# A change to a kernel

A Trainium2 kernel in raw Bass. Each change is traced through the code before it is run; then its result is given, and at the end why.

## The inputs

From the reference program:

~~~python
D_MODEL = 1024
BATCH = 1
SEQ = 256
DEPTH = 2
N_META = 16
LRU_WIDTH = D_MODEL
LRU_HEADS = 4
LRU_BLOCK = LRU_WIDTH // LRU_HEADS
LRU_C = 8.0
CONV_WIDTH = 4
GDN_HEADS = 8
GDN_HEAD_DIM = 128
GDN_WIDTH = GDN_HEADS * GDN_HEAD_DIM
GDN_CHUNK = 64
AB_SPLITS = (LRU_WIDTH, 2 * LRU_WIDTH, 2 * LRU_WIDTH + 3 * GDN_WIDTH,
             2 * LRU_WIDTH + 4 * GDN_WIDTH, 2 * LRU_WIDTH + 4 * GDN_WIDTH + GDN_HEADS)
AB_IN_COLS = 2 * LRU_WIDTH + 4 * GDN_WIDTH + 2 * GDN_HEADS
AB_MIX_WIDTH = LRU_WIDTH + GDN_WIDTH
S5_GROUP = 16
S5_STATE = 64
S5_GROUPS = D_MODEL // S5_GROUP
N_EXPERTS = 64
TOP_K = 8
N_GROUPS = 8
TOPK_GROUPS = 4
EXPERT_FF = 256
SHARED_FF = 256
ROUTED_SCALE = 2.5
ALPHA = (2.0 * DEPTH) ** 0.25
BETA = (8.0 * DEPTH) ** -0.25
N_EVEN = (DEPTH + 1) // 2
N_ODD = DEPTH // 2
LN_EPS = 1e-5
NORM_EPS = 1e-6
kernel_name = 'hybrid_rglru_gdn_s5_moe_deepnorm'
~~~

The reference program's inputs, by name, type and shape:

~~~text
x: float32 [1, 256, 1024]
meta_tokens: float32 [16, 1024]
ab_w_in: float32 [1, 1024, 6160]
ab_conv_w: float32 [1, 4, 1024]
ab_conv_b: float32 [1, 1024]
lru_w_r: float32 [1, 4, 256, 256]
lru_b_r: float32 [1, 1024]
lru_w_i: float32 [1, 4, 256, 256]
lru_b_i: float32 [1, 1024]
lru_lambda: float32 [1, 1024]
gdn_conv_w: float32 [1, 4, 3072]
gdn_a_log: float32 [1, 8]
gdn_dt_bias: float32 [1, 8]
gdn_norm_w: float32 [1, 128]
ab_w_out: float32 [1, 2048, 1024]
s5_lambda_re: float32 [1, 64, 64]
s5_lambda_im: float32 [1, 64, 64]
s5_log_dt: float32 [1, 64]
s5_b_re: float32 [1, 64, 64, 16]
s5_b_im: float32 [1, 64, 64, 16]
s5_c_re: float32 [1, 64, 16, 64]
s5_c_im: float32 [1, 64, 16, 64]
s5_d: float32 [1, 1024]
s5_w_out: float32 [1, 1024, 2048]
moe_w_router: float32 [2, 1024, 64]
moe_router_bias: float32 [2, 64]
moe_w_gate: float32 [2, 64, 1024, 256]
moe_w_up: float32 [2, 64, 1024, 256]
moe_w_down: float32 [2, 64, 256, 1024]
moe_shared_w_gate: float32 [2, 1024, 256]
moe_shared_w_up: float32 [2, 1024, 256]
moe_shared_w_down: float32 [2, 256, 1024]
ln_mix_g: float32 [2, 1024]
ln_mix_b: float32 [2, 1024]
ln_ffn_g: float32 [2, 1024]
ln_ffn_b: float32 [2, 1024]
~~~

## The kernel

This version passes the check below. Parts that the changes do not touch are left out, as marked.

~~~python
import math
from contextlib import ExitStack
import numpy as np
import concourse.bass as bass
from concourse import mybir
ALU = mybir.AluOpType
ACT = mybir.ActivationFunctionType
AX_X = mybir.AxisListType.X
F32 = mybir.dt.float32
I32 = mybir.dt.int32
U32 = mybir.dt.uint32
P = 128
# ... lines 13 to 15 left out
T = META + SEQ
DC = D // P
DEPTH = 2
# ... lines 19 to 27 left out
CHUNKS = ((0, META), (META, P), (META + P, P))
LEVELS = 6
HALF = P // 2
# ... lines 31 to 36 left out
E = 64
# ... lines 38 to 40 left out
AHEAD = 3
# ... lines 42 to 50 left out
WIDTHS = (2, 2, 4, 4) + 14 * (2,) + (4,) + 5 * (2,) + (4, 2, 4)
STARTS = [sum(WIDTHS[:i]) for i in range(len(WIDTHS))]
UNITS = [range(j, j + n) for j, n in zip(STARTS, WIDTHS)]
PAIR_RANKS = sum(n for n in WIDTHS if n == 2)
def first_rank(i):
    same = sum(n for n in WIDTHS[:i] if n == WIDTHS[i])
# ... lines 57 to 73 left out
def times_loaded(layer, j, among=range(E)):
    same = [n for n in among if SLOT_OF[n] == SLOT_OF[j]]
# ... lines 76 to 97 left out
        self.eng, self.sem, self.n = eng, sem, 0
# ... lines 99 to 102 left out
class Signals:
# ... lines 104 to 107 left out
    def __call__(self, name):
        self.held.append(self.nc.alloc_semaphore(self.prefix + name, num=self.numbers[len(self.held)]))
# ... lines 110 to 120 left out
    odd, even, both = free[:ODD_STAGE], free[ODD_STAGE:-EXCHANGE], free[-EXCHANGE:]
# ... lines 122 to 140 left out
        mm = pe.matmul(out, lru_w[:, g, m // 2, q, (m % 2) * P:(m % 2 + 1) * P], mem["xa"][:, 2 * (m // 2) + q, :],
                       start=(q == 0), stop=(q == 1))
# ... lines 143 to 145 left out
def in_projection(nc, k, ctx, mem):
# ... lines 147 to 154 left out
    with ExitStack() as inner:
        sem = inner.enter_context(Signals(nc, mem["numbers"]["odd"]))
        upper, low = mem["upper"], mem["route_consts"]
        ps, sums = mem["bank"][0:4], mem["bank"][4:6]
        sq = inner.enter_context(nc.sbuf_tensor("qk_squares", [P, 4, T], F32))
        root = inner.enter_context(nc.sbuf_tensor("qk_roots", [P, T], F32))
        small = inner.enter_context(nc.sbuf_tensor("decay_scratch", [BD_ROWS, 5, T], F32))
# ... lines 162 to 168 left out
        decayed, rows_out, rows_in = sem("decays_done"), sem("head_rows_stored"), sem("head_rows_spread")
        squared, summed, rooted, normed = sem("qk_squared"), sem("qk_summed"), sem("qk_rooted"), sem("qk_normed")
# ... lines 171 to 202 left out
        with nc.Block(no_gpsimd_drain=True) as block:
# ... lines 204 to 322 left out
            def _(act):
# ... lines 324 to 331 left out
                for n in range(N + 2):
# ... lines 333 to 335 left out
                    if n < N:
                        m, src = IN_ORDER[n], ps[place(n) % 4][:, 0:T]
                        act.wait_ge(proj_done, place(n) + 1)
                        if n in conv_at:
                            tap = CONV - 1
                            if m < 24:
                                act.activation(qkv[:, m, :], src, ACT.Identity,
                                               scale=conv_w[:, m, tap:tap + 1]).then_inc(started, 1)
                            else:
                                act.activation(xa[:, m - 32, :], src, ACT.Identity,
                                               scale=conv_w[:, m - 8, tap:tap + 1], bias=conv_b[:, m - 32:m - 31]).then_inc(started, 1)
# ... lines 347 to 358 left out
                    if n in (10, 18, 26, 34):
# ... lines 360 to 364 left out
                        act.activation(root[:], sums[g % 2][:, 0:T], ACT.Sqrt, scale=float(P) if q else 1.0,
                                       bias=eps[:, q:q + 1]).then_inc(rooted, 1)
# ... lines 367 to 401 left out
            def _(dve):
# ... lines 403 to 433 left out
                for cs, n in enumerate(conv_at):
# ... lines 435 to 454 left out
                    if n in norms_at:
                        g = norms_at.index(n)
                        dve.wait_ge(rows_in, norms_in[g])
                        normal = qkv[:, 4 * g:4 * g + 4, :]
                        dve.tensor_tensor(normal, normal, norms[g], ALU.mult).then_inc(normed, 1)
                    if n in (40, 44):
                        half = slice(n - 40, n - 36)
                        dve.wait_ge(normed, 2)
                        dve.wait_ge(rows_in, beta_in)
                        dve.tensor_tensor(kb_o[:, half], kb_o[:, half], keys[:, half], ALU.mult)
                dve.wait_ge(rows_in, decays_in)
def group_mixers(nc, k, ctx, mem):
    qkv, xa, y, ring = mem["qkv"], mem["xa"], mem["y"], mem["dense"]
    ident, ident2, offmask, causal = mem["ident"], mem["ident2"], mem["offmask"], mem["causal"]
    keys, queries, values = qkv[:, 0:8, :], qkv[:, 8:16, :], qkv[:, 16:24, :]
    gb, kb = mem["gb"], mem["kb_o"]
    JOIN, AHEAD = LEVELS, 6
    SETS = [(1, 0, 4), (1, 4, 4), (2, 0, 4), (2, 4, 4), (0, 0, 8)]
    with ExitStack() as inner:
        sem = inner.enter_context(Signals(nc, mem["numbers"]["even"]))
        sb = lambda name, shape: inner.enter_context(nc.sbuf_tensor(name, shape, F32))
        bank = mem["bank"]
# ... lines 477 to 496 left out
        S = flat_values[:, 0:HEADS * P].rearrange("p (h d) -> p h d", h=HEADS)
# ... lines 498 to 522 left out
        masked = [w for w in work if w[0] < LEVELS]
        width = lambda s: HALF if s < 4 else META
        heads = lambda s: SETS[s][2]
        halves = (slice(0, HALF), slice(HALF, P))
# ... lines 527 to 534 left out
        with nc.Block(no_gpsimd_drain=True) as block:
            @block.sync
            def _(sp):
# ... lines 538 to 548 left out
                for name in EXPERT_CONSTS:
                    sp.dma_start(mem[name][:], k[name]).then_inc(mem["expert_consts"], 16)
# ... lines 551 to 560 left out
            def _(pe):
# ... lines 562 to 573 left out
                for i in range(12):
                    cc, q, half = i // 4, i // 2 % 2, i % 2
                    t0, n = CHUNKS[cc]
# ... lines 577 to 582 left out
                for s, (cc, h0, nh) in enumerate(SETS):
                    t0, n = CHUNKS[cc]
# ... lines 585 to 644 left out
                def solve_rhs(i):
                    cc, half = rec[i]
                    t0, n = CHUNKS[cc]
# ... lines 648 to 656 left out
                def new_values(i):
                    cc, half = rec[i]
                    t0, n = CHUNKS[cc]
# ... lines 660 to 671 left out
                def outputs(i):
                    cc, half = rec[i]
                    t0, n = CHUNKS[cc]
# ... lines 675 to 779 left out
            def _(act):
                for i in range(16):
                    act.wait_ge(*((mem["gates_ahead"], i + 1) if i < GATES_AHEAD else (s_lg, i - GATES_AHEAD + 1)))
                    act.activation(gates[:, i, :], lru_gate_bank(mem, i), ACT.Tanh, scale=0.5,
                                   bias=mem["lru_b"][:, i:i + 1]).then_inc(s_gate, 1)
# ... lines 785 to 797 left out
                for c in range(DC):
                    act.wait_ge(s_u, c + 1)
                    act.activation(lru_t[:, c, :], gates[:, c, :], ACT.Tanh, scale=c8[:, c:c + 1],
                                   bias=c8[:, c:c + 1]).then_inc(s_th, 1)
                act.wait_ge(s_th, DC)
                for c in range(DC):
                    act.activation(gates[:, c, :], gates[:, c, :], ACT.Exp, scale=c8[:, c:c + 1],
                                   bias=c8[:, c:c + 1]).then_inc(s_th, 1)
                act.wait_ge(s_th, 2 * DC)
                act.wait_ge(s_kk, 2 * len(SETS))
                def values_in(i):
# ... lines 809 to 814 left out
                    act.copy(vn[0:n, half, :], bank[value_bank(i)][0:n, :]).then_inc(s_vnc, 1)
                def roots(i):
# ... lines 817 to 824 left out
                    act.activation(o_rt[0:n, cc, hs], o_sq[0:n, cc, hs], ACT.Sqrt, scale=1.0 / P,
                                   bias=mem["eps"][0:n, 0:1]).then_inc(s_rt, 1)
                def state_in(i):
                    act.wait_ge(s_s, i + 1)
                    act.copy(S[:, 4 * i:4 * i + 4, :], bank[6 + i][:].rearrange("p (h d) -> p h d", h=4)).then_inc(s_sc, 1)
                for i, (lv, s) in enumerate(work):
# ... lines 831 to 839 left out
                    act.copy(T1[rows, i % 2, cols], bank[i % 2][rows, cols]).then_inc(s_t1c, 1)
# ... lines 841 to 843 left out
                    if i % 3 == 0 and 0 < i <= 3 * DC:
                        c = i // 3 - 1
                        act.wait_ge(s_m, c + 1)
                        act.activation(lru_t[:, c, :], lru_t[:, c, :], ACT.Sqrt, scale=-0.25).then_inc(s_sqrt, 1)
# ... lines 848 to 890 left out
            def _(dve):
# ... lines 892 to 905 left out
                for s, (cc, h0, nh) in enumerate(SETS):
                    t0, n = CHUNKS[cc]
# ... lines 908 to 918 left out
                for i in range(12):
                    cc, q, half = i // 4, i // 2 % 2, i % 2
                    t0, n = CHUNKS[cc]
# ... lines 922 to 1022 left out
                def gate_rows(i):
                    cc, half = rec[i]
                    t0, n = CHUNKS[cc]
# ... lines 1026 to 1091 left out
EXPERT_CONSTS = ("sort_par", "unit_first", "spread_pos", "slot_id", "tok", "pair_base")
# ... lines 1093 to 1111 left out
def layer_norm(mem, sem, sb):
    hN, acc, ones, ln, eps = mem["hT"], mem["acc"], mem["ones"], mem["ln_par"], mem["eps"]
    sums, sqs = mem["bank"][0:2]
    sq, mean, rstd = sb("ln_sq", [P, DC, T]), sb("ln_mean", [P, T]), sb("ln_rstd", [P, T])
    meaned, centred, squared, sq_summed, logged, rooted, scaled, out = (sem(f"ln_{n}") for n in (
# ... lines 1117 to 1122 left out
    def scalar(act):
        for c in range(DC):
            act.wait_ge(centred, c + 1)
            act.activation(sq[:, c, :], hN[:, c, :], ACT.Square).then_inc(squared, 1)
        act.wait_ge(sq_summed, 1)
        act.activation(rstd[:], sqs[:, 0:T], ACT.Ln, scale=1.0 / D, bias=eps[:, 2:3]).then_inc(logged, 1)
        act.wait_ge(logged, 1)
        act.activation(rstd[:], rstd[:], ACT.Exp, scale=-0.5).then_inc(rooted, 1)
        for c in range(DC):
            gain, shift = (ln[:, (2 + i) * DC + c:(2 + i) * DC + c + 1] for i in range(2))
            act.wait_ge(scaled, c + 1)
            act.activation(hN[:, c, :], hN[:, c, :], ACT.Identity, scale=gain, bias=shift).then_inc(out, 1)
    def vector(dve):
        dve.tensor_scalar(mean[:], sums[:, 0:T], 1.0 / D, None, ALU.mult).then_inc(meaned, 1)
        dve.wait_ge(meaned, 1)
        for c in range(DC):
            dve.tensor_tensor(hN[:, c, :], acc[:, c, :], mean[:], ALU.subtract).then_inc(centred, 1)
        dve.wait_ge(rooted, 1)
        for c in range(DC):
            dve.tensor_tensor(hN[:, c, :], hN[:, c, :], rstd[:], ALU.mult).then_inc(scaled, 1)
# ... lines 1143 to 1145 left out
def expert_exchange(nc, mem, layer, held):
    W = T - first_token(layer)
    sem = held.enter_context(Signals(nc, mem["numbers"]["exchange"], f"x{layer}_", layer == DEPTH - 1))
    sb = lambda name, shape, dt=F32: held.enter_context(nc.sbuf_tensor(f"x{layer}_{name}", shape, dt))
    ex = {"xg": sb("xg", [P, 2, D]), "selw": sb("selw", [P, AHEAD, P]), "gsb": sb("gsb", [P, 2, W]), "hit": sb("hit", [P, W]),
          "sg": sb("sg", [P, 4, W]), "idf": sb("idf", [P, 1]), "idx": sb("idx", [P, 4, 1], I32)}
    for name in ("xg_zero", "going", "unit_selected", "rows_broadcast", "gates_in", "scatter_ready", "index_summed",
                 "index_ready"):
        ex[name] = sem(name)
# ... lines 1155 to 1158 left out
        mem["gate_up_5"] = sb("gate_up_5", [P, GATE_UP])
# ... lines 1160 to 1162 left out
def shared_half(pe, mem, ex, hN, bank, j, cs=range(DC)):
    q, m = divmod(j, FC)
    W, w_gu = hN.shape[-1], shared_weights(mem)[0]
    for c in cs:
        mm = pe.matmul(bank[:, 0:W], w_gu[:, c, q * FF + m * P:q * FF + (m + 1) * P], hN[:, c, :],
                       start=(c == 0), stop=(c == DC - 1))
    if cs[-1] == DC - 1:
        mm.then_inc(ex["sh_gu"], 1)
# ... lines 1171 to 1178 left out
def is_wide(i):
    return int(len(UNITS[i]) == 4)
def select_unit(dve, mem, ex, i, shift):
    dve.tensor_scalar(ex["selw"][:, i % AHEAD, :], mem["spread_pos"][:, is_wide(i), :], shift, None,
                      ALU.is_equal).then_inc(ex["unit_selected"], 1)
def spread_unit(pe, mem, ex, i, banks, W):
    pe.wait_ge(ex["unit_selected"], i + 1)
    selw, pg = ex["selw"][:, i % AHEAD, :], mem["pg"]
    pe.matmul(banks[0][:, 0:W], selw[0:E], pg[0:E, 0:W], start=True, stop=True)
    pe.matmul(banks[1][:, 0:W], selw[E:], pg[E:, 0:W], start=True, stop=True).then_inc(ex["rows_broadcast"], 1)
def gates_in(act, ex, i, banks, W):
    act.wait_ge(ex["rows_broadcast"], i + 1)
    if i >= 2:
        act.wait_ge(ex["scatter_ready"], i - 1)
    act.copy(ex["gsb"][:, i % 2], banks[1][:, 0:W]).then_inc(ex["gates_in"], 1)
def place_unit(dve, mem, ex, i, banks, W):
    scatter_unit(dve, mem, ex, i, banks, W)
    locate_unit(dve, mem, ex, i, banks, W)
def scatter_unit(dve, mem, ex, i, banks, W):
    dve.wait_ge(ex["gates_in"], i + 1)
    mine = mem["slot_id"][:, is_wide(i):is_wide(i) + 1]
    dve.scalar_tensor_tensor(out=ex["sg"][:, i % 4, :], in0=banks[0][:, 0:W], scalar=mine, in1=ex["gsb"][:, i % 2],
                             op0=ALU.is_equal, op1=ALU.mult).then_inc(ex["scatter_ready"], 1)
def locate_unit(dve, mem, ex, i, banks, W):
    dve.wait_ge(ex["rows_broadcast"], i + 1)
    mine = mem["slot_id"][:, is_wide(i):is_wide(i) + 1]
    if i > 0:
        dve.wait_ge(ex["index_ready"], i)
    dve.scalar_tensor_tensor(out=ex["hit"][:], in0=banks[0][:, 0:W], scalar=mine, in1=mem["tok"][:, 0:W],
                             op0=ALU.is_equal, op1=ALU.mult, accum_out=ex["idf"][:]).then_inc(ex["index_summed"], 1)
    dve.wait_ge(ex["index_summed"], i + 1)
    if i >= 4:
        dve.wait_ge(ex["gathered"][i % 2], 16 * ((i - 4) // 2 + 1))
    dve.tensor_scalar_add(ex["idx"][:, i % 4, :], ex["idf"][:], OUTSIDE).then_inc(ex["index_ready"], 1)
def gather(pool, mem, ex, i):
    pool.wait_ge(ex["index_ready"], i + 1)
    pool.sem_inc(ex["going"], 1)
    pool.indirect_dma_start(
        out=ex["xg"][:, i % 2, :], out_offset=None, in_=mem["rows_dram"],
        in_offset=bass.IndirectOffsetOnAxis(ap=ex["idx"][:, i % 4, :], axis=0),
        bounds_check=T - 1, oob_is_err=False).then_inc(ex["gathered"][i % 2], 16)
def norm_and_route(nc, k, mem, layer, ex):
    first, tiles = first_token(layer), token_tiles(layer)
    W, NT = T - first, len(tiles)
    hN, ident, pg, ones, ln, eps = mem["hT"][:, :, first:], mem["ident"], mem["pg"], mem["ones"], mem["ln_par"], mem["eps"]
    with ExitStack() as inner:
# ... lines 1225 to 1231 stand in the diff
        key_ps, sort_ps = bank[5], bank[3]
        sq, mean, rstd = mem["acc"][:, :, 0:W], sb("mean", [P, W]), sb("rstd", [P, W])
        rows = rows_of(mem["acc"], 2)
        tail = sb("rows_tail", [META, D]) if NT > 2 else None
        row_tile = lambda tt: rows[:, tt, :] if tt < 2 else tail[:]
# ... lines 1237 to 1244 stand in the diff
        m8 = sb("m8", [P, NT * GROUPS, 8])
        gs, g8, gm = (sb(n, [P, NT, GROUPS]) for n in ("gs", "g8", "gm"))
        t8, ws = sb("t8", [P, NT, 8]), sb("ws", [P, NT])
        maskT = sb("maskT", [E, W])
        cm, key, rank, extra = (sb(n, [E, 1]) for n in ("cm", "key", "rank", "extra"))
        keys, above, at_rank = (sb(n, [E, E]) for n in ("keys", "above", "at_rank"))
        row, rank2 = sb("row", [1, E]), sb("rank2", [P, 1])
        sort = mem["sort_par"]
        key_off, number, ranks, twice, extras = (sort[:, a:b] for a, b in (
            (0, 1), (1, 2), (2, 2 + E), (2 + E, 2 + E + P), (2 + E + P, 2 + 2 * E + P)))
        ahead, warm = halves_ahead(layer), sb("warm", [1, 1])
        loaded, gu_ready = mem["router_loaded"], mem["shared_gate_up_ready"]
        meaned, centred, squared, sq_summed, sd_ready, rooted, scaled, out = (sem(n) for n in (
            "meaned", "centred", "squared", "sq_summed", "deviation", "rooted", "scaled", "normed"))
        weighed, biased, bias_in, logits, logit_in, scored = (sem(n) for n in (
            "weights_scaled", "bias_summed", "bias_in", "logits_summed", "logits_scaled", "scored"))
        score_turned, rows_t, rows_c, stored = sem("scores_turned"), sem("rows_turned"), sem("rows_copied"), mem["rows_stored"]
        step_s, selected, gated, ranked, masked, placed = (sem(n) for n in (
            "step", "selected", "gated", "ranked", "mask_in", "placed"))
# ... lines 1264 to 1269 stand in the diff
            @block.sync
            def _(sp):
                load_shared_down(sp, k, mem, layer)
                sp.wait_ge(asked, layer + 1)
                sp.wait_ge(ordered, 1)
                load_expert(sp, k, mem, layer, FIXED)
            @block.gpsimd
            def _(pool):
                pool.memset(ex["xg"][:], 0.0).then_inc(ex["xg_zero"], 1)
# ... lines 1279 to 1284 stand in the diff
                pool.wait_ge(stored, 16 * sum(len(token_tiles(la)) for la in range(layer + 1)))
                pool.wait_ge(ex["xg_zero"], 1)
                for i in range(2):
                    gather(pool, mem, ex, i)
                    pool.sem_inc(asked, 1)
            @block.tensor
# ... lines 1291 to 1297 stand in the diff
                    mm = pe.matmul(sqs[:, 0:W], ones[:], sq[:, c, :], start=(c == 0), stop=(c == DC - 1))
# ... lines 1299 to 1313 stand in the diff
                    pe.wait_ge(out, 4 * half + 4)
                    if i == 3:
                        pe.wait_ge(bias_in, 1)
                    elif i >= 4:
                        pe.wait_ge(rows_c, i - 3)
                    for c in range(4):
                        mm = pe.transpose(row_ps[i][0:n, c * P:(c + 1) * P], hN[:, 4 * half + c, t0:t0 + n], ident[:])
                    mm.then_inc(rows_t, 1)
                for i in range(2 * NT):
# ... lines 1323 to 1360 stand in the diff
                    act.activation(sq[:, c, :], hN[:, c, :], ACT.Square).then_inc(squared, 1)
# ... lines 1362 to 1384 stand in the diff
            def _(dve):
                step = Chain(dve, step_s)
                link = step.done
                dve.tensor_scalar(mean[:], sums[:, 0:W], 1.0 / D, None, ALU.mult).then_inc(meaned, 1)
                dve.wait_ge(meaned, 1)
                for c in range(DC):
# ... lines 1391 to 1409 stand in the diff
                    ins = dve.max(out=m8[:, i, :], in_=bi[:, i // GROUPS, (i % GROUPS) * 8:(i % GROUPS + 1) * 8])
                link(ins)
                gsf = gs[:].rearrange("p t g -> p (t g)")
                link(dve.tensor_tensor(gsf, m8[:, :, 0], m8[:, :, 1], ALU.add))
                for tt in range(NT):
                    ins = dve.max(out=g8[:, tt, :], in_=gs[:, tt, :])
                link(ins)
                link(dve.memset(g8[:, :, TOP_GROUPS:], 3e30))
                for tt in range(NT):
                    ins = dve.match_replace(out=gm[:, tt, :], in_to_replace=g8[:, tt, :], in_values=gs[:, tt, :],
                                            imm_value=-3e30)
# ... lines 1421 to 1423 left out
                link(dve.scalar_tensor_tensor(out=flat(mb),
                                              in0=gm[:].rearrange("p t g -> p (t g)").unsqueeze(2).broadcast_to(
                                                  [P, NT * GROUPS, 8]),
                                              scalar=-2e30, in1=flat(bi), op0=ALU.mult, op1=ALU.add))
                for tt in range(NT):
                    ins = dve.max(out=t8[:, tt, :], in_=mb[:, tt, :])
                link(ins)
                for tt in range(NT):
                    ins = dve.match_replace(out=mr[:, tt, :], in_to_replace=t8[:, tt, :], in_values=mb[:, tt, :],
                                            imm_value=-3e30)
                link(ins)
                dve.tensor_tensor(sel, mr[:], mb[:], ALU.not_equal).then_inc(selected, 1)
                dve.wait_ge(selected, 1)
                link(dve.tensor_tensor(gt, sc, sel, ALU.mult))
                link(dve.tensor_reduce(ws[:], gt, AX_X, ALU.add))
# ... lines 1439 to 1463 stand in the diff
                for i in range(2):
                    scatter_unit(dve, mem, ex, i, spread_ps[i], W)
                link(dve.tensor_copy(rank2[:], sort_ps[:, 2 * E:2 * E + 1]))
                dve.tensor_scalar(mem["unit_shift"][:], mem["unit_first"][:, 0:len(UNITS)], rank2[:, 0:1], None, ALU.add)
                link(dve.tensor_tensor(row[:], sort_ps[0:1, E:2 * E], extras[0:1], ALU.add))
                link(dve.tensor_reduce(rank2[0:1], row[:], AX_X, ALU.max))
                dve.tensor_copy(mem["count"][:], rank2[0:1]).then_inc(maxed, 1)
                dve.wait_ge(ex["rows_broadcast"], 2)
                link(dve.scalar_tensor_tensor(out=pg[0:E, 0:W], in0=maskT[:], scalar=extra[:, 0:1], in1=pg[0:E, 0:W],
                                              op0=ALU.mult, op1=ALU.add))
                for m in range(ahead - FC):
                    shared_gate(dve, mem, ex, sh_ps, m, W)
def experts(nc, k, mem, layer, ex, out=None):
    acc, ident, pg = mem["acc"], mem["ident"], mem["pg"]
    shift, xg, sg = mem["unit_shift"], ex["xg"], ex["sg"]
    gate_in, idf_ok, gathered = ex["gates_in"], ex["index_summed"], ex["gathered"]
    first, last, N = first_token(layer), layer == DEPTH - 1, len(UNITS)
    W = T - first
    PIECES = 2 * FC if last else DC
    total, out_rows = rows_of(mem["acc"], 2), rows_of(mem["hT"], 2)
    with ExitStack() as inner:
        sem = inner.enter_context(Signals(nc, mem["numbers"]["even"], f"e{layer}_", layer == DEPTH - 1))
        sb = lambda name, shape, dt=F32: inner.enter_context(nc.sbuf_tensor(f"e{layer}_{name}", shape, dt))
        bank = mem["bank"]
        t0b, t1b, gub, atb, y0b, y1b = bank[:6]
        cb = bank[6:] + [y0b, y1b]
        xgT = sb("xgT", [P, 2, DC, P])
        sl, ac, aT, ys = sb("sl", [P, FF]), sb("ac", [P, FF]), sb("aT", [P, FC, P]), view(mem["route_consts"], 0, D)
        gu_ready, dn_ready = mem["gate_up_ready"], mem["down_ready"]
        sh_dn, sh_out = sem("sh_down"), sem("sh_out")
        hN, shared_act = mem["hT"][:, :, first:], mem["shared_act"][:, :, 0:W]
# ... lines 1495 to 1498 left out
        gu, sil, mul, at, ate = sem("gate_up"), sem("silu"), sem("gated_act"), sem("act_turned"), sem("act_in")
        dn, ye0, ye1, cmm, addd = sem("down"), sem("y_in_a"), sem("y_in_b"), sem("combined"), sem("added")
        summed = sem("columns_summed")
        sh_ps, ahead = (None, bank[7], y0b, y1b), halves_ahead(layer)
        spread_to = lambda i: (y0b, y1b) if i < AHEAD else (t0b, t1b)
        def piece(m):
            return slice(m % 2 * P, (m % 2 + 1) * P), m % 2, m // 2, slice(m // 2 * BLOCK, (m // 2 + 1) * BLOCK)
        rounds = more_rounds(k, mem, layer, sem, (addd, PIECES * N), PIECES, piece, dict(
            bank=bank, xg=xg, xgT=xgT, selw=ex["selw"], basew=ex["selw"][:, 1, :], gsb=ex["gsb"], hit=ex["hit"], sg=sg,
            idf=ex["idf"], idx=ex["idx"], sl=sl, ac=ac,
            aT=aT, ys=ys, gu_w=lambda e: gate_up_weights(mem, ROUND_SLOT + e), dn_w=lambda e: down_weights(mem, ROUND_SLOT + e)))
        parts = sb("row_sums", [P, 4]) if last else None
        final = final_norm(k, mem, sem, out, total, out_rows, parts, xg, xgT, addd, PIECES * N) if last else None
        with nc.Block(no_gpsimd_drain=not last) as block:
            @block.sync
            def _(sp):
                def experts_after(i):
                    js = [j for j in LOADS[i] if j != SHARED_NEXT]
                    es = [expert_at(sp, mem, j) for j in js]
                    if js[0] in IN_HALVES:
                        for half, freed in enumerate((gu_low, gu)):
# ... lines 1520 to 1560 left out
            def _(pe):
# ... lines 1562 to 1575 left out
                def gate_up(i, low_done=None):
                    n = P // len(UNITS[i])
                    for j in UNITS[i]:
                        if j in IN_HALVES:
                            pe.wait_ge(mem["gate_up_low_ready"][SLOT_OF[j]], times_loaded(layer, j, IN_HALVES))
                        else:
                            pe.wait_ge(gu_ready[SLOT_OF[j]], times_loaded(layer, j))
# ... lines 1583 to 1586 left out
                    for c in range(DC):
                        if c == DC // 2 and low_done is not None:
                            low_done()
                        for j in UNITS[i] if c == DC // 2 else ():
                            if j in IN_HALVES:
                                pe.wait_ge(gu_ready[SLOT_OF[j]], times_loaded(layer, j))
# ... lines 1593 to 1694 left out
            def _(act):
                def turned_in(i):
# ... lines 1697 to 1699 left out
                    act.copy(xgT[:, i % 2, 0:4, :], t0b[:].rearrange("p (c n) -> p c n", c=4)).then_inc(ev0, 1)
# ... lines 1701 to 1703 left out
                for i in range(N):
# ... lines 1705 to 1715 left out
                    act.copy(aT[:], atb[:, 0:FF].rearrange("p (f n) -> p f n", f=FC)).then_inc(ate, 1)
# ... lines 1717 to 1721 left out
                    act.copy(ys[:, 0:BLOCK], y0b[:]).then_inc(ye0, 1)
# ... lines 1723 to 1726 left out
            def _(dve):
                def select(i):
                    dve.wait_ge(ex["rows_broadcast"], i - AHEAD + 1)
# ... lines 1730 to 1802 left out
def final_norm(k, mem, sem, out, total, out_rows, parts, xg, xgT, addd, done):
    small = mem["unit_shift"]
    neg_mean, var, std, rstd = (small[:, 2 * i:2 * i + 2] for i in range(4))
    affine = mem["dense"][:].rearrange("p i c n -> p (i c n)")[:, 0:2 * D].rearrange("p (i d) -> p i d", i=2)
    centred_rows, squares = xg, xgT[:].rearrange("p i c n -> p i (c n)")
    table_held, affine_in, centre, spread, rooted, scaled, ready, stored = (sem(n) for n in (
# ... lines 1809 to 1821 left out
    def scalar(act):
        act.wait_ge(table_held, 1)
        for tile in range(2):
# ... lines 1825 to 1828 left out
            act.activation(std[:, tile:tile + 1], var[:, tile:tile + 1], ACT.Sqrt, scale=1.0 / D,
                           bias=mem["eps"][:, 2:3]).then_inc(rooted, 1)
    def vector(dve):
# ... lines 1832 to 1836 left out
        for tile in range(2):
            dve.wait_ge(centre, tile + 1)
            dve.scalar_tensor_tensor(out=centred_rows[:, tile, :], in0=total[:, tile, :], scalar=neg_mean[:, tile:tile + 1],
                                     in1=affine[:, 0, :], op0=ALU.add, op1=ALU.mult).then_inc(scaled, 1)
        for tile in range(2):
            dve.wait_ge(rooted, tile + 1)
            dve.reciprocal(rstd[:, tile:tile + 1], std[:, tile:tile + 1]).then_inc(scaled, 1)
            dve.wait_ge(scaled, 3 + tile)
# ... lines 1845 to 1850 left out
def more_rounds(k, mem, layer, sem, main, PIECES, piece, buf):
    acc, ident, pg, base, slot_id, tok = (mem[n] for n in ("acc", "ident", "pg", "pair_base", "slot_id", "tok"))
    bank, xg, xgT, selw, basew, gsb, hit, sg, idf, idx, sl, ac, aT, ys, gu_w, dn_w = (buf[n] for n in (
        "bank", "xg", "xgT", "selw", "basew", "gsb", "hit", "sg", "idf", "idx", "sl", "ac", "aT", "ys", "gu_w", "dn_w"))
    t0b, t1b, gub, atb, y0b, y1b, c0b, c1b = bank
    W, last = T - first_token(layer), layer == DEPTH - 1
    gu_ready, dn_ready, passed = sem("round_gate_up_ready"), sem("round_down_ready"), sem("round_passed")
    round_set, picked, rows_bc, gate_in, placed, indexed, going, gathered = (sem(f"round_{n}") for n in (
        "set", "picked", "rows_broadcast", "gates_in", "placed", "indexed", "gather_going", "gathered"))
    turned, in_a, in_b, gu, silu, mul, at, ate = (sem(f"round_{n}") for n in (
        "turned", "turned_in_a", "turned_in_b", "gate_up", "silu", "gated", "act_turned", "act_in"))
# ... lines 1862 to 1878 left out
    def sync(sp, longest):
        def item(p, n):
            for e in range(2):
                w_gate_up, w_down = expert_slot(mem, ROUND_SLOT + e)
                sp.dma_start(w_gate_up, k["moe_gate_up"][layer, p * 2 + e]).then_inc(gu_ready, 16)
# ... lines 1884 to 1894 left out
    def tensor(pe, longest, summed):
        def item(p, n):
            pe.wait_ge(picked, n)
            pe.matmul(t0b[:, 0:W], selw[0:E, 0, :], pg[0:E, 0:W], start=True, stop=True)
            pe.matmul(t1b[:, 0:W], selw[E:, 0, :], pg[E:, 0:W], start=True, stop=True).then_inc(rows_bc, 1)
# ... lines 1900 to 1907 left out
            pe.wait_ge(gu_ready, n * 32)
# ... lines 1909 to 1944 left out
    def scalar(act, longest, at_end=None):
        def item(p, n):
            act.wait_ge(rows_bc, n)
            act.copy(gsb[:, 0], t1b[:, 0:W]).then_inc(gate_in, 1)
            act.wait_ge(turned, n)
            act.copy(xgT[:, 0, 0:4, :], t0b[:].rearrange("p (c n) -> p c n", c=4)).then_inc(in_a, 1)
# ... lines 1951 to 1953 left out
            act.copy(aT[:], atb[:, 0:FF].rearrange("p (f n) -> p f n", f=FC)).then_inc(ate, 1)
            act.wait_ge(dn, n)
            act.copy(ys[:, 0:BLOCK], y0b[:]).then_inc(y_a, 1)
        over_items(act, longest, item, at_end=at_end)
    def vector(dve, longest, total, parts):
        def new_round(r):
            dve.tensor_scalar_add(pg[0:E, 0:W], pg[0:E, 0:W], -float(SLOTS)).then_inc(round_set, 1)
# ... lines 1961 to 1963 left out
        def item(p, n):
            dve.tensor_scalar(selw[:, 0, :], basew[:], 0.0, None, ALU.is_equal).then_inc(picked, 1)
            dve.wait_ge(gate_in, n)
            dve.tensor_scalar_add(basew[:], basew[:], -2.0).then_inc(placed, 1)
            dve.scalar_tensor_tensor(out=sg[:, 0, :], in0=t0b[:, 0:W], scalar=slot_id[:, 0:1], in1=gsb[:, 0],
                                     op0=ALU.is_equal, op1=ALU.mult).then_inc(placed, 1)
            dve.scalar_tensor_tensor(out=hit[:], in0=t0b[:, 0:W], scalar=slot_id[:, 0:1], in1=tok[:, 0:W],
                                     op0=ALU.is_equal, op1=ALU.mult, accum_out=idf[:]).then_inc(placed, 1)
            dve.wait_ge(placed, n * 3)
# ... lines 1973 to 2033 left out
def s5_sines(act, act_sem, phase_sem, mem):
# ... lines 2035 to 2041 left out
    act.activation(par[:, 6, :], par[:, 3, :], ACT.Sin, scale=0.5).then_inc(act_sem, 1)
# ... lines 2043 to 2202 left out
def s5_mixer(nc, k, mem, ex, buffers):
    hT, ring = mem["hT"], mem["dense"]
    with ExitStack() as outer:
        first = first_token(DEPTH - 1)
        W, FS = T - first, first // STEP
        hN = hT[:, :, first:]
# ... lines 2209 to 2355 left out
        with ExitStack() as inner:
            sem = glu
            mem["experts"] = ex.enter_context(nc.sbuf_tensor("experts1", [P, 4, 3 * D * FF // P], F32))
            ps, sums = mem["bank"][0:4], mem["bank"][4]
# ... lines 2360 to 2420 left out
def trunk(nc, k, out, phases=4):
    with ExitStack() as ctx:
        sb = lambda name, shape, dt=F32: ctx.enter_context(nc.sbuf_tensor(name, shape, dt))
        sem = lambda name: ctx.enter_context(nc.semaphore(name))
        mem = {
            "hT": sb("hT", [P, DC, T]), "dense": sb("dense_ring", [P, 2, DC, BLOCK]),
            "ident": sb("ident", [P, P]), "ones": sb("ones", [P, P]), "eps": sb("eps", [P, 3]),
            "ln_par": sb("ln_par", [P, 8 * DC]), "s5_d": sb("s5_d", [P, DC]),
            "s5_rho": sb("s5_rho", [P, S5_TILES]),
            "consts_loaded": sem("consts_loaded"), "rows_stored": sem("rows_stored"), "expert_consts": sem("expert_consts_loaded"),
# ... lines 2431 to 2459 left out
        with ExitStack() as mix:
            msb = lambda name, shape, dt=F32: mix.enter_context(nc.sbuf_tensor(name, shape, dt))
            mem |= {
# ... lines 2463 to 2470 left out
                "lru_w_ready": mix.enter_context(nc.semaphore("lru_w_ready")),
                "gates_ahead": mix.enter_context(nc.semaphore("lru_gates_ahead")),
# ... lines 2473 to 2479 left out
        ex = ctx.enter_context(ExitStack())
# ... lines 2481 to 2494 left out
def constants():
# ... lines 2496 to 2498 left out
    row, col = i[:, None] % HALF, np.arange(HALF)[None, :]
# ... lines 2500 to 2502 left out
    ex = np.arange(E)
# ... lines 2504 to 2510 left out
    return {
        "ident": np.eye(P, dtype=f), "ident2": np.tile(np.eye(HALF, dtype=f), (2, 1)), "offmask": offmask,
        "causal": np.where(i[None, :] >= i[:, None], 0.0, -1e4).astype(f),
        "eps": np.tile(np.array([[NORM_EPS, NORM_EPS * P, LN_EPS]], f), (P, 1)),
        "after": (t[None, None, :] > tile_tok[:, :, None]).astype(f),
# ... lines 2516 to 2518 left out
        "unit_first": np.concatenate([np.tile(-first, (P, 1)), i[:, None] % E - first[None, 0:2]], axis=1).astype(f),
# ... lines 2520 to 2549 left out
    for layer in range(DEPTH):
# ... lines 2551 to 2598 left out
~~~

## The check

Each version is built for the chip and then run in the instruction-level simulator with its race detector on. The run must end, and the outputs must be finite and agree with the reference within bounds. A version can fail by a data race, a semaphore race, a deadlock, NaN or inf, wrong values, a read of memory that it has not written, or a refusal by the build. The simulator fills memory that was never written with NaN and refuses most reads of bytes that still belong to an earlier tile. The race detector takes semaphore waits and drains, with what follows from them, as order. Queue order serves between TensorE's matmuls and transposes, except in the row-tile case below; on another engine it does not order a compute instruction's write after an earlier compute instruction's read, whatever the distance. It also counts as data races, when nothing orders them, two engines on one PSUM bank and 32-partition quadrant, reads included; two matmuls from different row tiles of one tiling mode into one bank and quadrant; and two Pool instructions in which different Q7 cores both read or both write the same 16 partitions, the cores being counted from each operand's start partition. A wait on an engine's compute instruction covers its earlier compute instructions. Most reads of SBUF or PSUM bytes last written under another tensor's name are refused, padding included.

## Change 1, to the kernel above

~~~diff
--- before.py
+++ after.py
@@ -1225,7 +1225,7 @@
         sem = inner.enter_context(Signals(nc, mem["numbers"]["odd"], f"r{layer}_"))
         sb = lambda name, shape, dt=F32: inner.enter_context(nc.sbuf_tensor(f"r{layer}_{name}", shape, dt))
         bank = mem["bank"]
-        sums, sqs, lg_ps, bias_ps, sc_ps, rank_ps, both_ps = (bank[b] for b in (4, 5, 6, 7, 0, 5, 3))
+        sums, sqs, lg_ps, bias_ps, sc_ps, rank_ps, mask_ps, gate_ps = (bank[b] for b in (4, 5, 6, 7, 0, 5, 3, 4))
         row_ps = [bank[b] for b in (1, 2, 3, 7, 1, 2)]
         sh_ps = [bank[b] for b in (6, 4, 5, 3)]
         spread_ps = ((bank[1], bank[2]), (bank[7], bank[0]))
@@ -1237,8 +1237,8 @@
         wr, rb, after = (mem[n] for n in ("router_w", "router_b", "after"))
         steady = after.rearrange("p a t -> p (a t)")[:, 0:2 * P]
         wg = sb("wg", [P, DC, E]) if layer == DEPTH - 1 else view(mem["gate_up_5"], 0, DC, E)
-        lgT = sb("logits", [E, W]) if layer == DEPTH - 1 else mem["gate_up_5"][0:E, DC * E:DC * E + W]
-        bias = sb("logit_bias", [E, 1])
+        lgT = sb("logits", [P, W]) if layer == DEPTH - 1 else mem["gate_up_5"][:, DC * E:DC * E + W]
+        bias, halves = sb("logit_bias", [1, E]), (slice(0, E), slice(E, 2 * E))
         bi, mb, mr = (sb(n, [P, NT, E]) for n in ("bi", "mb", "mr"))
         sg2 = sb("sel_gates", [P, NT, 2, E])
         sel, gt = sg2[:, :, 0, :], sg2[:, :, 1, :]
@@ -1264,6 +1264,7 @@
         keyed, spread, placed_by, sorted_, maxed = (sem(n) for n in (
             "keys_ready", "keys_spread", "ranks_ready", "sorted", "count_ready"))
         warmed, ordered, asked = sem("table_held"), sem("order_ready"), sem("gather_asked")
+        scaled_late, gates_spread = sem("scaled_on_pool"), sem("gates_spread")
         gain = lambda c: ln[:, 4 * layer * DC + c:4 * layer * DC + c + 1]
         shift = lambda c: ln[:, (4 * layer + 1) * DC + c:(4 * layer + 1) * DC + c + 1]
         with nc.Block(no_gpsimd_drain=True) as block:
@@ -1279,6 +1280,10 @@
                 pool.wait_ge(loaded, 48 * (layer + 1))
                 pool.tensor_tensor(wg[:], wr[:], ln[:, 4 * layer * DC:(4 * layer + 1) * DC].unsqueeze(2).broadcast_to(
                     [P, DC, E]), ALU.mult).then_inc(weighed, 1)
+                pool.wait_ge(rooted, 1)
+                pool.wait_ge(logits, DC)
+                for c in range(3, DC):
+                    pool.tensor_tensor(hN[:, c, :], hN[:, c, :], mean[:], ALU.mult).then_inc(scaled_late, 1)
                 for tt, (t0, n) in enumerate(tiles):
                     pool.wait_ge(rows_c, NT + tt + 1)
                     pool.dma_start(mem["rows_dram"][t0:t0 + n, :], row_tile(tt)[0:n]).then_inc(stored, 16)
@@ -1291,7 +1296,7 @@
             def _(pe):
                 pe.wait_ge(loaded, 48 * (layer + 1))
                 for c in range(DC):
-                    mm = pe.matmul(bias_ps[0:E, 0:1], wr[:, c, :], shift(c), start=(c == 0), stop=(c == DC - 1))
+                    mm = pe.matmul(bias_ps[0:1, 0:E], shift(c), wr[:, c, :], start=(c == 0), stop=(c == DC - 1))
                 mm.then_inc(biased, 1)
                 for c in range(DC):
                     pe.wait_ge(squared, c + 1)
@@ -1299,15 +1304,21 @@
                 mm.then_inc(sq_summed, 1)
                 pe.wait_ge(weighed, 1)
                 for c in range(DC):
-                    pe.matmul(lg_ps[0:E, 0:W], wg[:, c, :], hN[:, c, :], start=(c == 0), stop=(c == DC - 1)).then_inc(logits, 1)
+                    pe.matmul(lg_ps[halves[c % 2], 0:W], wg[:, c, :], hN[:, c, :], start=(c < 2),
+                              stop=(c == DC - 1)).then_inc(logits, 1)
+                pe.wait_ge(bias_in, 1)
+                pe.wait_ge(sd_ready, 1)
+                pe.matmul(lg_ps[halves[0], 0:W], bias[:], rstd[0:1, 0:W], start=False, stop=True).then_inc(logits, 1)
                 def stay_busy(n):
                     for _ in range(n):
                         pe.matmul(bank[4][:, 0:2 * P], ident[:], steady, start=True, stop=True)
-                stay_busy(2)
-                pe.wait_ge(scored, 1)
+                pe.wait_ge(logit_in, 1)
                 for tt, (t0, n) in enumerate(tiles):
-                    mm = pe.transpose(sc_ps[0:n, tt * E:(tt + 1) * E], lgT[:, t0:t0 + n], ident[0:E, 0:E])
+                    for q, rows_in in enumerate(halves):
+                        mm = pe.matmul(sc_ps[0:n, tt * E:(tt + 1) * E], lgT[rows_in, t0:t0 + n], ident[rows_in, rows_in],
+                                       start=(q == 0), stop=(q == 1))
                 mm.then_inc(score_turned, 1)
+                stay_busy(4)
                 def turn_rows(i):
                     half, tt = divmod(i, NT)
                     t0, n = tiles[tt]
@@ -1323,38 +1334,45 @@
                     if i == NT:
                         stay_busy(1)
                     turn_rows(i)
-                stay_busy(2)
+                pe.wait_ge(gu_ready, 16 * (layer + 1))
+                shared_half(pe, mem, ex, hN, sh_ps[0], 0, range(0, 2))
                 pe.wait_ge(selected, 1)
+                pe.wait_ge(rows_c, 3)
+                for tt, (t0, n) in enumerate(tiles):
+                    mm = pe.transpose(mask_ps[0:E, t0:t0 + n], sel[0:n, tt, :], ident[0:n, 0:n])
+                mm.then_inc(ranked, 1)
                 for tt, (t0, n) in enumerate(tiles):
                     mm = pe.matmul(rank_ps[0:E, t0:W], sel[0:n, tt, :], after[0:n, tt, t0:W],
                                    start=(tt == 0), stop=(tt == NT - 1))
                 mm.then_inc(ranked, 1)
+                pe.wait_ge(rows_c, 2 * NT)
+                pe.wait_ge(placed, 1)
+                for i in range(2):
+                    pe.wait_ge(ex["unit_selected"], i + 1)
+                    pe.matmul(spread_ps[i][0][:, 0:W], ex["selw"][0:E, i, :], pg[0:E, 0:W], start=True,
+                              stop=True).then_inc(ex["rows_broadcast"], 1)
                 pe.wait_ge(gated, 1)
-                pe.wait_ge(rows_c, 3)
                 for tt, (t0, n) in enumerate(tiles):
-                    mm = pe.transpose(both_ps[:, t0:t0 + n], sg2[0:n, tt].rearrange("p q e -> p (q e)"), ident[0:n, 0:n])
+                    mm = pe.matmul(gate_ps[E:, t0:t0 + n], gt[0:n, tt, :], ident[0:n, 0:n], start=True, stop=True)
                 mm.then_inc(ranked, 1)
-                stay_busy(2)
-                pe.wait_ge(placed, 2)
-                pe.wait_ge(rows_c, 2 * NT)
-                for i in range(2):
-                    spread_unit(pe, mem, ex, i, spread_ps[i], W)
+                shared_half(pe, mem, ex, hN, sh_ps[0], 0, range(2, 3))
                 pe.wait_ge(mem["expert_consts"], 16 * len(EXPERT_CONSTS))
                 pe.wait_ge(keyed, 1)
                 pe.matmul(key_ps[0:E, 0:E], ones[0:E, 0:E], keys[:], start=True, stop=True).then_inc(spread, 1)
-                stay_busy(1)
-                pe.wait_ge(masked, 1)
+                pe.wait_ge(masked, 2)
+                for i in range(2):
+                    pe.matmul(spread_ps[i][1][:, 0:W], ex["selw"][E:, i, :], pg[E:, 0:W], start=True,
+                              stop=True).then_inc(gates_spread, 1)
+                shared_half(pe, mem, ex, hN, sh_ps[0], 0, range(3, 4))
                 pe.wait_ge(placed_by, 2)
                 pe.matmul(sort_ps[:, 2 * E:2 * E + 1], twice, rank[:], start=True, stop=True)
                 pe.matmul(sort_ps[0:1, 0:E], number, at_rank[:], start=True, stop=True)
                 pe.matmul(sort_ps[0:1, E:2 * E], cm[:], at_rank[:], start=True, stop=True).then_inc(sorted_, 1)
-                pe.wait_ge(gu_ready, 16 * (layer + 1))
-                for j in range(ahead):
-                    shared_half(pe, mem, ex, hN, sh_ps[j], j)
+                shared_half(pe, mem, ex, hN, sh_ps[0], 0, range(4, DC))
             @block.scalar
             def _(act):
                 def normal(c):
-                    act.wait_ge(scaled, c + 1)
+                    act.wait_ge(*((scaled, c + 1) if c < 3 else (scaled_late, c - 2)))
                     act.activation(hN[:, c, :], hN[:, c, :], ACT.Identity, scale=gain(c), bias=shift(c)).then_inc(out, 1)
                 for c in range(DC):
                     act.wait_ge(centred, c + 1)
@@ -1362,23 +1380,23 @@
                 act.wait_ge(sq_summed, 1)
                 act.activation(rstd[:], sqs[:, 0:W], ACT.Sqrt, scale=1.0 / D, bias=eps[:, 2:3]).then_inc(sd_ready, 1)
                 act.activation(warm[:], eps[0:1, 0:1], ACT.Sigmoid).then_inc(warmed, 1)
-                for c in range(3):
-                    normal(c)
-                act.wait_ge(logit_in, 1)
-                act.wait_ge(bias_in, 1)
-                act.activation(lgT[:], lgT[:], ACT.Sigmoid, bias=bias[:, 0:1]).then_inc(scored, 1)
-                for c in range(3, DC):
+                normal(0)
+                act.wait_ge(score_turned, 1)
+                act.activation(sc_ps[:, 0:NT * E], sc_ps[:, 0:NT * E], ACT.Sigmoid).then_inc(scored, 1)
+                for c in range(1, DC):
                     normal(c)
                 for i in range(2 * NT):
                     half, tt = divmod(i, NT)
                     n = tiles[tt][1]
                     act.wait_ge(rows_t, i + 1)
                     act.copy(row_tile(tt)[0:n, half * BLOCK:(half + 1) * BLOCK], row_ps[i][0:n, :]).then_inc(rows_c, 1)
-                act.wait_ge(ranked, 2)
-                act.copy(maskT[:], both_ps[0:E, 0:W]).then_inc(masked, 1)
-                act.copy(pg[E:, 0:W], both_ps[E:, 0:W]).then_inc(placed, 1)
+                act.wait_ge(ranked, 1)
+                act.copy(maskT[:], mask_ps[0:E, 0:W]).then_inc(masked, 1)
+                act.wait_ge(ranked, 3)
+                act.copy(pg[E:, 0:W], gate_ps[E:, 0:W]).then_inc(masked, 1)
                 for i in range(2):
-                    gates_in(act, ex, i, spread_ps[i], W)
+                    act.wait_ge(gates_spread, i + 1)
+                    act.copy(ex["gsb"][:, i], spread_ps[i][1][:, 0:W]).then_inc(ex["gates_in"], 1)
                 for m in range(min(ahead, FC)):
                     shared_silu(act, mem, ex, sh_ps, m, W)
             @block.vector
@@ -1391,19 +1409,22 @@
                     dve.tensor_tensor(hN[:, c, :], hN[:, c, :], mean[:], ALU.subtract).then_inc(centred, 1)
                 def scale(c):
                     dve.wait_ge(logits, c + 1)
-                    dve.tensor_tensor(hN[:, c, :], hN[:, c, :], rstd[:], ALU.mult).then_inc(scaled, 1)
+                    dve.tensor_tensor(hN[:, c, :], hN[:, c, :], mean[:], ALU.mult).then_inc(scaled, 1)
                 dve.wait_ge(biased, 1)
-                dve.tensor_copy(bias[:], bias_ps[0:E, 0:1]).then_inc(bias_in, 1)
+                dve.tensor_copy(bias[:], bias_ps[0:1, 0:E]).then_inc(bias_in, 1)
+                dve.wait_ge(mem["expert_consts"], 16 * len(EXPERT_CONSTS))
+                fixed = mem["unit_first"]
+                for i in range(2):
+                    select_unit(dve, mem, ex, i, fixed[:, len(UNITS) + i:len(UNITS) + i + 1])
+                dve.wait_ge(centred, DC)
                 dve.wait_ge(sd_ready, 1)
-                dve.reciprocal(rstd[:], rstd[:]).then_inc(rooted, 1)
+                dve.reciprocal(mean[:], rstd[:]).then_inc(rooted, 1)
                 dve.wait_ge(rooted, 1)
-                for c in range(0, 4):
+                dve.wait_ge(logits, DC + 1)
+                dve.tensor_tensor(lgT[:], lg_ps[:, 0:W], mean[:], ALU.mult).then_inc(logit_in, 1)
+                for c in range(3):
                     scale(c)
-                dve.wait_ge(logits, DC)
-                dve.tensor_tensor(lgT[:], lg_ps[0:E, 0:W], rstd[0:E], ALU.mult).then_inc(logit_in, 1)
-                for c in range(4, DC):
-                    scale(c)
-                dve.wait_ge(score_turned, 1)
+                dve.wait_ge(scored, 1)
                 sc = sc_ps[:, 0:NT * E].rearrange("p (t e) -> p t e", t=NT)
                 link(dve.tensor_tensor(bi[:], sc, rb[:].unsqueeze(1).broadcast_to([P, NT, E]), ALU.add))
                 for i in range(NT * GROUPS):
@@ -1439,25 +1460,22 @@
                 link(dve.reciprocal(ws[:], ws[:]))
                 link(dve.tensor_scalar(ws[:], ws[:], SCALE, None, ALU.mult))
                 dve.tensor_tensor(gt, gt, ws[:].unsqueeze(2).broadcast_to([P, NT, E]), ALU.mult).then_inc(gated, 1)
-                dve.wait_ge(mem["expert_consts"], 16 * len(EXPERT_CONSTS))
-                fixed = mem["unit_first"]
-                for i in range(2):
-                    select_unit(dve, mem, ex, i, fixed[:, len(UNITS) + i:len(UNITS) + i + 1])
+                dve.wait_ge(ranked, 2)
                 dve.wait_ge(masked, 1)
                 dve.scalar_tensor_tensor(out=pg[0:E, 0:W], in0=rank_ps[0:E, 0:W], scalar=1.0, in1=maskT[:],
                                          op0=ALU.add, op1=ALU.mult).then_inc(placed, 1)
-                dve.wait_ge(placed, 2)
+                dve.wait_ge(placed, 1)
                 link(dve.tensor_reduce(cm[:], pg[0:E, 0:W], AX_X, ALU.max))
+                locate_unit(dve, mem, ex, 0, spread_ps[0], W)
                 link(dve.scalar_tensor_tensor(out=key[:], in0=cm[:], scalar=float(E), in1=key_off, op0=ALU.mult,
                                               op1=ALU.add))
                 dve.tensor_scalar(keys[:], ident[0:E, 0:E], key[:, 0:1], None, ALU.mult).then_inc(keyed, 1)
-                locate_unit(dve, mem, ex, 0, spread_ps[0], W)
+                locate_unit(dve, mem, ex, 1, spread_ps[1], W)
                 dve.wait_ge(spread, 1)
                 dve.scalar_tensor_tensor(out=above[:], in0=key_ps[0:E, 0:E], scalar=key[:, 0:1], in1=ones[0:E, 0:E],
                                          op0=ALU.is_gt, op1=ALU.mult, accum_out=rank[:]).then_inc(placed_by, 1)
                 dve.wait_ge(placed_by, 1)
                 dve.tensor_scalar(at_rank[:], ranks, rank[:, 0:1], None, ALU.is_equal).then_inc(placed_by, 1)
-                locate_unit(dve, mem, ex, 1, spread_ps[1], W)
                 link(dve.tensor_scalar(extra[:], rank[:], PAIR_RANKS - 0.5, float(SLOTS // 2), ALU.is_gt, ALU.mult))
                 dve.wait_ge(sorted_, 1)
                 dve.tensor_copy(mem["order"][:], sort_ps[0:1, 0:E]).then_inc(ordered, 1)
~~~

### Trace

1. Hunks in order.
 - Names: `both_ps` (bank 3) becomes `mask_ps` (bank 3) and `gate_ps` (bank 4).
 - `lgT` grows to 128 partitions. `bias` becomes `[1, E]`. `halves` = partitions 0-63 and 64-127.
 - New semaphores `scaled_late` and `gates_spread`.
 - Pool scales `hN` chunks 3..7 by `mean`.
 - PE: bias as a row. Logits go to two halves of bank 6, plus a K=1 bias matmul. Score turning becomes two K=64 matmuls per token tile into bank 0. `stay_busy` moves, `shared_half` j=0 is cut into pieces, and the mask/gate transposes and the spreads are split.
 - ACT: sigmoid in place on `sc_ps`; `masked` counts 2; copies into `gsb` wait `gates_spread`.
 - DVE: unit selection moves early, the reciprocal goes into `mean`, `lgT` is scaled from 128 partitions, and the `locate_unit` calls move.

2. Bias row. `pe.matmul(bias_ps[0:1, 0:E], shift(c), wr[:, c, :], ...)`: K=128, M=1, N=64, output `[1, 64]` in bank 7. DVE copies it after `biased`, then `bias_in` = 1. Shapes agree, and the read follows its wait.

3. Logits. Chunk 0 goes to `lg_ps[0:64]` with `start=True`, chunk 1 to `lg_ps[64:128]` with `start=True`; chunks 2..7 alternate with `start=False`. Does the second start clear the first half's bits? The Trainium skill's PSUM page limits the clearing to the bank and the quadrants written: quadrants 0-1 for one half, 2-3 for the other. The clears are disjoint. All eight use K=128, so they are one row tile and differ only in column tile. `logits` reaches 8.

4. Bias matmul: `bias[:]` is `[1, 64]`, `rstd[0:1, 0:W]` is one row holding the deviation, `start=False` onto half 0, whose bits are set. The value is bias × sd, and multiplying by 1/sd restores bias. Its K=1 uses a different tiling mode from K=128, which the stated rule (one tiling mode) does not name. `logits` = 9, matching `dve.wait_ge(logits, DC + 1)`.

5. `mean` as the reciprocal. Do subtractions still read `mean`? `dve.wait_ge(centred, DC)` closes that before `dve.reciprocal(mean[:], rstd[:])`. The bias matmul reads `rstd`, which nobody overwrites now. Pool waits `rooted` 1 before reading `mean`, and `logits` 8 before writing `hN`; PE's reads of `hN` are finished by then. The Square reads on ACT precede `sd_ready`, hence `rooted`. DVE scales chunks 0..2 and Pool 3..7, so these are disjoint. ACT's `normal(3)` waits `scaled_late` 1 and `normal(7)` waits 5, which Pool's five increments meet.

6. Score turning. DVE writes `lgT[:]` over 128 partitions from `lg_ps`, then `logit_in`; PE waits it. The loop body is:
 `pe.matmul(sc_ps[0:n, tt * E:(tt + 1) * E], lgT[rows_in, t0:t0 + n], ident[rows_in, rows_in], start=(q == 0), stop=(q == 1))`.
 For a 128-token tile at q=0: the stationary operand starts at SBUF partition 0, K=64, M=128, output in bank 0, partitions 0-127. At q=1: the operands start at partition 64, K=64, M=128, same bank, same columns, same four quadrants. The Trainium skill's TensorE page takes the row position from where the operands start in SBUF, so these are row tiles 0 and 64 of one tiling mode.
 Is there any wait between q=0 and q=1? The body has none; the only increment, `mm.then_inc(score_turned, 1)`, comes after all tiles. Nor is there a wait between q=1 of one tile and q=0 of the next.
 Does TensorE queue order close it? The PSUM page says that different row tiles cannot access the same bank at the same time, that software must synchronise them, and that such a pair was measured to raise a collision or give wrong sums. The check likewise excepts row tiles from queue order.
 The removed code used one `pe.transpose` from `lgT` on partitions 0-63, a single row tile, so the conflict is new. It is a data race on bank 0.

7. Could it be harmless because the two add up? The arithmetic is right: half 0 plus half 1, each through its identity block, gives the summed logits. Ordering remains absent, and the detector's rule concerns exactly this pair. The finding stands, for both layers, unconditionally.

8. Other pairs with K=64 at both row positions: the spreads. `spread_ps[i][0]` from rows 0-63 goes to banks 1 and 7; `spread_ps[i][1]` from rows 64-127 goes to banks 2 and 0. The two row tiles never share a bank here.

9. Sigmoid in place: `sc_ps` is read and written by ACT after `score_turned`; DVE waits `scored`. It is fp32, legal in PSUM. Rows beyond n of a short tile are read, as DVE's add also reads them; their earlier writer is in left-out lines.

10. Bank 4: `stay_busy(4)` follows `logit_in`, which follows `meaned`, so DVE's read of `sums` is finished. `gate_ps` is written later on the same queue, and ACT reads it after `ranked` 3; the following `shared_half` pieces write bank 6, not bank 4. Bank 6 itself was read by DVE before `logit_in`, so it is free.

11. Counts: `ranked` goes mask 1, rank 2, gates 3; the waits are 1, 2, 3. `placed` has one increment and waits of 1. `masked`: DVE waits 1, PE waits 2. `rows_broadcast` reaches 2 from the two first spreads, and `locate_unit` waits 1 and 2. DVE's `scatter_unit` waits `gates_in` 1 and 2, which ACT's two copies meet. No cycle appears among these.

12. Removed loop: `for j in range(ahead)` is replaced by j=0 alone, while ACT still runs `range(min(ahead, FC))` of `shared_silu`. If `halves_ahead(layer)` exceeds 1, later halves would lack a producer here. Its body is left out, so this stays a possibility of a hang, reached later than step 6.

13. Weighing: the row-tile conflict on bank 0 is printed in full, needs no particular schedule, and comes before the score-dependent work. The possible missing shared halves come later and rest on unseen lines. The forecast is a data race at the score-turning matmuls.

Verdict before the run: it fails with a data race (chance of passing: 8 in 100).

### Result

The version failed with a data race.

~~~text
PsumBankConflict: PSUM bank conflict (core 0): PE WRITE(banks) and the earlier PE WRITE(banks) both use PSUM bank 0, partitions 0-31, and nothing orders them: the earlier instruction is PE instruction #1430 and engine PE is only synchronized with PE instructions through #1429. PSUM collision: two Tensor Engine matmuls from different row tiles (stationary operands at SBUF partitions 0 and 64, tiling mode 64x128) write the same PSUM bank quadrant (partitions 0-127 and 0-127) without ordering. The PE array runs different row tiles of one tiling mode concurrently; on trn2 this is NRT error 1004 (PSUM_COLLISION) at 4 or more fp32 columns per matmul and silently wrong sums at 1-2 columns.
Prior Instruction I-3956 :  PE Matmult wait:S[r0_logits_scaled]>=1 out=[dt.float32@banks_set:[[4096, 128], [1, 64]]] in=[dt.float32@ident_set:[[128, 64], [1, 64]], dt.float32@upper_set+25088:[[28672, 64], [1, 128]]] start_tensor_calc=True stop_tensor_calc=False tile_size=(64, 128) tile_position=(0, 0) 
Current Instruction I-3957 :  PE Matmult out=[dt.float32@banks_set:[[4096, 128], [1, 64]]] in=[dt.float32@ident_set+8256:[[128, 64], [1, 64]], dt.float32@upper_set+1860096:[[28672, 64], [1, 128]]] start_tensor_calc=False stop_tensor_calc=True tile_size=(64, 128) tile_position=(64, 0) 
~~~

## Trying a fix

Step 6 found this: I-3956 and I-3957 are its q=0 and q=1 matmuls, at row positions 0 and 64 of mode 64x128, in bank 0. A repair must sum both halves from one row tile. Step 12's missing halves are supplied too, should `ahead` exceed 1.

~~~diff
--- before.py
+++ after.py
@@ -1316,5 +1316,5 @@
                 for tt, (t0, n) in enumerate(tiles):
                     for q, rows_in in enumerate(halves):
-                        mm = pe.matmul(sc_ps[0:n, tt * E:(tt + 1) * E], lgT[rows_in, t0:t0 + n], ident[rows_in, rows_in],
+                        mm = pe.matmul(sc_ps[0:n, tt * E:(tt + 1) * E], lgT[:, t0:t0 + n], ident[:, rows_in],
                                        start=(q == 0), stop=(q == 1))
                 mm.then_inc(score_turned, 1)
@@ -1370,4 +1370,6 @@
                 pe.matmul(sort_ps[0:1, E:2 * E], cm[:], at_rank[:], start=True, stop=True).then_inc(sorted_, 1)
                 shared_half(pe, mem, ex, hN, sh_ps[0], 0, range(4, DC))
+                for j in range(1, ahead):
+                    shared_half(pe, mem, ex, hN, sh_ps[j], j)
             @block.scalar
             def _(act):
~~~

Both matmuls now use K=128, so queue order serves. `ident[:, rows_in]` selects one half of the 128 written partitions of `lgT`, and the accumulation gives the same sum. The added loop is empty when `ahead` is 1; otherwise it restores the removed halves after the reads of banks 4 and 5. The main risk is a later race or a count that the first stop hid, since the scores onward have not run. Chance of passing: 80 in 100.

The patched version passed the check.

The run confirms that the conflict on bank 0 is gone; the patched version was not run on a chip. The first hunk cures the fault and gives up nothing of the change; it is not the only repair, as "must" in the try suggests. A wait on the earlier matmul's completion at every change of row tile would also mend it, between q=0 and q=1 and between q=1 of one token tile and q=0 of the next; a wait between q=0 and q=1 alone would leave the second pair unordered. The loop over `range(1, ahead)` guesses at left-out lines, and no run tested it alone. With `ahead` at 4 it would write `sort_ps`'s bank 3 with no wait for DVE's reads.

## Why change 1 failed

The deciding rule stands in the message, and the Trainium skill's PSUM page states it too: different row tiles may not access one bank at the same time, and software must order them. Before the change these lines were protected because every `pe.transpose` into `sc_ps` took `lgT` from partitions 0-63, a single row tile, for which TensorE queue order serves.

A chip would be harmed: at 64 fp32 columns the PSUM page and the message both give error 1004 (not run).

The trace in hindsight. Step 6 decided it, and step 7 rightly refused to let correct arithmetic stand in for order. Step 9 left the rows beyond n of a short tile to left-out lines, and step 12 rested on the unprinted `halves_ahead` and `shared_silu`. The pass of the patched version settles for the simulator the K=1 bias matmul of step 4 and the short tile rows of step 9. It does not settle the possible hang of step 12, because the patched version also carries the loop for the later halves.

To carry over. When two matmuls of one tiling mode write one PSUM bank and quadrant, whether they accumulate or not, check where each one's operands start in SBUF: starts at 0 and 64 with K=64, for example, are different row tiles, which TensorE queue order does not order. Take both from one row tile, give them separate banks, or put a wait between them.
